# A change to a kernel

A Trainium2 kernel in Tile. Each change is traced through the code before it is run; then its result is given, and at the end why.

## The inputs

From the reference program:

~~~python
D_MODEL = 2048
BATCH = 1
SEQ = 256
DEPTH = 1
CONV_WIDTH = D_MODEL
CONV_K = 3
HEAD_DIM = 128
DILATED_PATTERNS = ((128, 1), (512, 4), (2048, 16))
N_GROUPS = 3
HEADS_PER_GROUP = 8
N_HEADS = N_GROUPS * HEADS_PER_GROUP
ATTN_WIDTH = N_HEADS * HEAD_DIM
ATTN_OUT_WIDTH = HEADS_PER_GROUP * HEAD_DIM
ROT_DIM = HEAD_DIM // 4
ROPE_THETA = 500000.0
BLOCK = 128
D_FF = 5632
FFN_CONV_K = 3
EPS = 1e-6
IN_COLS = 3 * CONV_WIDTH + 3 * ATTN_WIDTH + 2 * D_MODEL
kernel_name = "hybrid_shortconv_dilated_attn_convffn"
_drawn_inputs = setup_inputs
def setup_inputs(seed: int = 0) -> dict:
    key = jax.random.key(seed)
    ks = jax.random.split(key, 16)
    f32 = jnp.float32
    def normal(k, shape, fan_in):
        return jax.random.normal(k, shape, f32) * (fan_in ** -0.5)
    def gain(k, shape):
        return 1.0 + 0.01 * jax.random.normal(k, shape, f32)
    x = jax.random.normal(ks[0], (BATCH, SEQ, D_MODEL), f32)
    offset = jax.random.randint(ks[1], (BATCH, 1), 0, 1024, dtype=jnp.int32)
    positions = offset + jnp.arange(SEQ, dtype=jnp.int32)[None, :]
    return {
        "x": x,
        "positions": positions,
        "mix_norm": gain(ks[2], (DEPTH, D_MODEL)),
        "w_in": normal(ks[3], (DEPTH, D_MODEL, IN_COLS), D_MODEL),
        "conv_mix_w": normal(ks[4], (DEPTH, CONV_K, CONV_WIDTH), CONV_K),
        "w_conv_out": normal(ks[5], (DEPTH, CONV_WIDTH, D_MODEL), CONV_WIDTH),
        "q_norm": gain(ks[6], (DEPTH, HEAD_DIM)),
        "k_norm": gain(ks[7], (DEPTH, HEAD_DIM)),
        "w_attn_out": normal(ks[8], (DEPTH, ATTN_OUT_WIDTH, D_MODEL), ATTN_OUT_WIDTH),
        "w_merge_out": normal(ks[9], (DEPTH, D_MODEL, D_MODEL), D_MODEL),
        "ffn_norm": gain(ks[10], (DEPTH, D_MODEL)),
        "w_up": normal(ks[11], (DEPTH, D_MODEL, 2 * D_FF), D_MODEL),
        "ffn_conv_w": normal(ks[12], (DEPTH, FFN_CONV_K, 2 * D_FF), FFN_CONV_K),
        "w_down": normal(ks[13], (DEPTH, D_FF, D_MODEL), D_FF),
    }
def setup_inputs(seed=0):
    import zlib
    import numpy as np
    out = dict(_drawn_inputs(seed))
    spreads = {}
    factors = {'mix_norm': 5.826, 'q_norm': 8.0, 'k_norm': 8.0, 'ffn_norm': 8.0}
    for name, (base, spread) in spreads.items():
        noise = np.random.default_rng([zlib.crc32(name.encode()), seed]).standard_normal(out[name].shape)
        drawn = base * np.exp(spread * noise) if base else spread * noise
        out[name] = __import__('jax').numpy.asarray(drawn.astype(out[name].dtype))
    for name, factor in factors.items():
        out[name] = (out[name] * factor).astype(out[name].dtype)
    return out
~~~

## The kernel

This version passes the check below.

~~~python
import math
from contextlib import ExitStack
import numpy as np
import concourse.bass as bass
import concourse.tile as tile
from concourse import mybir
from concourse.masks import make_identity
from concourse._compat import with_exitstack
F32 = mybir.dt.float32
F32R = mybir.dt.float32r
I32 = mybir.dt.int32
AF = mybir.ActivationFunctionType
ALU = mybir.AluOpType
AX = mybir.AxisListType
P = 128
D = 2048
S = 256
NT = S // P
KT = D // P
HD = 128
SLOTS = 8
GROUPS = 3
DILATIONS = (1, 4, 16)
SPAN = 128
ATTN_W = GROUPS * SLOTS * HD
FF = 5632
CW = 512
FW = 256
NF = FW // P
ROT = 32
HALF_ROT = 16
THETA = 500000.0
EPS = 1e-6
SCALE = HD ** -0.5
NEG = -3.0e38
COL_CB, COL_CC, COL_CX = 0, D, 2 * D
COL_Q = 3 * D
COL_K = COL_Q + ATTN_W
COL_V = COL_K + ATTN_W
COL_GC = COL_V + ATTN_W
COL_GA = COL_GC + D
K4_BUFS = 24
K2_BUFS = 18
RAW_BUFS = 6
WARM = 7
SPLIT_BUFS = 3
LOAD_AHEAD = 8
SPLIT_AHEAD = 2
def _round_bits(v, bits):
    m, e = math.frexp(v)
    return math.ldexp(round(m * 2 ** bits), e - bits)
@with_exitstack
def hybrid_block(ctx: ExitStack, tc: tile.TileContext, x, positions, mix_norm, w_in, conv_mix_w,
                 w_conv_out, q_norm, k_norm, w_attn_out, w_merge_out, ffn_norm, w_up, ffn_conv_w,
                 w_down, out):
    nc = tc.nc
    PS = bass.MemoryType.PSUM
    cpool = ctx.enter_context(tc.tile_pool(name="consts", bufs=1))
    wpool = ctx.enter_context(tc.tile_pool(name="weights", bufs=1))
    kpool = ctx.enter_context(tc.tile_pool(name="work", bufs=K4_BUFS))
    spool = ctx.enter_context(tc.tile_pool(name="small", bufs=2))
    ps_mm = ctx.enter_context(tc.tile_pool(name="ps_mm", bufs=2, space=PS))
    ps_sc = ctx.enter_context(tc.tile_pool(name="ps_sc", bufs=1, space=PS))
    ps_one = ctx.enter_context(tc.tile_pool(name="ps_one", bufs=2, space=PS))
    def k4(name, dtype=F32):
        return kpool.tile([P, 4 * S], dtype, tag="k4", name=name)
    def k2(name, dtype=F32):
        return kpool.tile([P, 2 * S], dtype, tag="k2", name=name, bufs=K2_BUFS)
    def bank(name):
        return ps_one.tile([P, 512], F32, tag="one", name=name)
    chunks = []
    raws, splits = {}, {}
    issued = {"load": 0, "split": 0}
    def load_to(n):
        while issued["load"] < min(n, len(chunks)):
            i = issued["load"]
            w, r0, kc, c0, cw = chunks[i]
            raws[i] = wpool.tile([P, kc, cw], F32, tag="raw", name="raw", bufs=RAW_BUFS)
            nc.sync.dma_start(raws[i], w[r0:r0 + kc * P, c0:c0 + cw].rearrange("(k p) n -> p k n", p=P))
            issued["load"] += 1
    def split_to(n):
        while issued["split"] < min(n, len(chunks)):
            i = issued["split"]
            load_to(i + 1)
            raw = raws.pop(i)
            hi = wpool.tile(list(raw.shape), F32R, tag="whi", name="whi", bufs=SPLIT_BUFS)
            lo = wpool.tile(list(raw.shape), F32R, tag="wlo", name="wlo", bufs=SPLIT_BUFS)
            last["act"] = nc.scalar.activation(hi, raw, AF.Copy)
            last["dve"] = nc.vector.tensor_tensor(lo, raw, hi.bitcast(F32), op=ALU.subtract)
            splits[i] = (hi, lo)
            issued["split"] += 1
    last = {}
    side = []
    def after(n, fn):
        cur["n"] += 1
        side.append((cur["chunk"] + n, cur["n"], fn))
    cur = {"chunk": 0, "n": 0}
    def pump():
        while True:
            due = sorted(t for t in side if t[0] <= cur["chunk"])
            if not due:
                return
            side.remove(due[0])
            due[0][2]()
    def behind(fn):
        def run():
            with tc.issue_after(last["act"].ins), tc.issue_after(last["dve"].ins):
                fn()
        return run
    def flush_side():
        while side:
            t = min(side)
            side.remove(t)
            t[2]()
    blocks, steps = [], []
    def block(w, c0, r0, kts, mode, src, evac, name, kc=None):
        full, cw = (4, FW) if mode == "F" else (2, CW)
        kc = kc or full
        b = {"kts": kts, "mode": mode, "src": src, "evac": evac, "name": name}
        blocks.append(b)
        for k in range(0, kts, kc):
            steps.append((b, k, kc))
            chunks.append((w, r0 + k * P, kc, c0, cw))
    def interleave(n):
        half = n // 2
        for seq in (steps, chunks):
            head = seq[:n]
            seq[:n] = [head[i // 2 + (i % 2) * half] for i in range(n)]
    def run_blocks():
        for i, (b, k, kc) in enumerate(steps):
            kts, src = b["kts"], b["src"]
            if k == 0:
                b["ps"] = ps_mm.tile([P, 2, 512], F32, tag="mm", name="ps_" + b["name"])
            ps = b["ps"]
            cur["chunk"] = i
            pump()
            load_to(i + LOAD_AHEAD)
            split_to(i + SPLIT_AHEAD)
            hi, lo = splits.pop(i)
            end = k + kc >= kts
            order = [(j, m) for j in range(kc) for m in range(2)]
            if end and b is blocks[-1]:
                order.sort(key=lambda jm: jm[1])
            for j, m in order:
                kt = k + j
                xs = src(kt)
                first, last = kt == 0, kt == kts - 1
                if b["mode"] == "F":
                    w_ = slice(m * P, (m + 1) * P)
                    nc.tensor.matmul(ps[:, m, :], hi[:, j, w_], xs, start=first, stop=False)
                    nc.tensor.matmul(ps[:, m, :S], lo[:, j, w_], xs[:, :S], start=False, stop=last)
                else:
                    sh, sl = xs[:, m * P:(m + 1) * P], xs[:, S + m * P:S + (m + 1) * P]
                    nc.tensor.matmul(ps[:, m, :], sh, hi[:, j, :], start=first, stop=False)
                    nc.tensor.matmul(ps[:, m, :], sh, lo[:, j, :], start=False, stop=False)
                    nc.tensor.matmul(ps[:, m, :], sl, hi[:, j, :], start=False, stop=last)
            if end:
                b["evac"](ps)
    ident = cpool.tile([P, P], F32, name="ident")
    make_identity(nc, ident)
    ones = cpool.tile([P, P], F32, name="ones")
    nc.vector.memset(ones, 1.0)
    warm = ps_sc.tile([P, 4, S], F32, tag="sc", name="warm")
    for i in range(WARM):
        nc.tensor.matmul(warm[:, 0, :P], ones, ones, start=True, stop=True)
    x_v = x.rearrange("b (t p) d -> p (b t) d", p=P)
    def load_x(t_, c, cw):
        v = t_.rearrange("p (t n) -> p t n", t=NT)
        nc.sync.dma_start(v, x_v[:, :, c * cw:(c + 1) * cw])
        return v
    prow = cpool.tile([P, P], F32, name="prow")
    nc.scalar.dma_start(prow[0:16, :], mix_norm.rearrange("l (c p) -> (l c) p", p=P))
    fcw = cpool.tile([88, 3, P], F32, name="fcw")
    gq = cpool.tile([P, HD], F32, name="gq")
    gk = cpool.tile([P, HD], F32, name="gk")
    pos = cpool.tile([P, NT], I32, name="pos")
    cols = cpool.tile([P, 80], F32, name="cols")
    fconv = cpool.tile([P, 3, 88], F32, name="fconv")
    def first_gains():
        tp = bank("tp")
        nc.tensor.transpose(tp[:, :16], prow[0:16, :], ident[0:16, 0:16])
        return nc.vector.tensor_copy(cols[:, 0:16], tp[:, :16])
    prow2 = cpool.tile([64, P], F32, name="prow2")
    def late_params():
        nc.gpsimd.dma_start(prow2[0:16, :], ffn_norm.rearrange("l (c p) -> (l c) p", p=P))
        nc.gpsimd.dma_start(prow2[16:64, :], conv_mix_w.rearrange("l k (c p) -> (l k c) p", p=P))
        nc.gpsimd.dma_start(fcw, ffn_conv_w.rearrange("l k (c p) -> c (l k) p", p=P))
        nc.gpsimd.dma_start(gq, q_norm.to_broadcast([P, HD]))
        nc.gpsimd.dma_start(gk, k_norm.to_broadcast([P, HD]))
        nc.gpsimd.dma_start(pos, positions.rearrange("b (t p) -> p (b t)", p=P))
    def late_cols():
        tq = bank("tp")
        for k in range(3):
            nc.tensor.transpose(tq[:, k * 88:(k + 1) * 88], fcw[:, k, :], ident[0:88, 0:88])
        nc.tensor.transpose(tq[:, 264:328], prow2, ident[0:64, 0:64])
        nc.vector.tensor_copy(fconv.rearrange("p k c -> p (k c)"), tq[:, :264])
        nc.vector.tensor_copy(cols[:, 16:80], tq[:, 264:328])
    def row_squares(xs, ssq, c):
        junk = k2("junk")
        n = xs.shape[2]
        for t in range(NT):
            nc.scalar.activation(junk[:, :n], xs[:, t, :], AF.Square, accum_out=ssq[:, t, c:c + 1])
    def parts(t_):
        return t_.rearrange("p (k h s) -> p k h s", k=2, h=2)
    def transposed(xs, i, gain0, store, name):
        store[i] = k4(name, F32R)
        pv = parts(store[i])
        tp_ = bank("tp")
        for k in range(2):
            for t in range(NT):
                nc.tensor.transpose(tp_[:, k * S + t * P:k * S + (t + 1) * P],
                                    xs[:, t, k * P:(k + 1) * P], ident)
        for k in range(2):
            g = cols[:, gain0 + 2 * i + k:gain0 + 2 * i + k + 1]
            src = tp_[:, k * S:(k + 1) * S]
            h = nc.scalar.activation(pv[:, k, 0, :], src, AF.Copy, scale=g)
            l = nc.vector.scalar_tensor_tensor(pv[:, k, 1, :], src, g, pv.bitcast(F32)[:, k, 0, :],
                                               op0=ALU.mult, op1=ALU.subtract)
        return h, l
    def rms_rows(ssq, name):
        r = cpool.tile([P, NT], F32, name=name)
        rb = cpool.tile([P, S], F32, name=name + "b")
        nc.vector.tensor_reduce(r, ssq, axis=AX.X, op=ALU.add)
        nc.vector.tensor_scalar(r, r, 1.0 / D, EPS, op0=ALU.mult, op1=ALU.add)
        nc.scalar.activation(r, r, AF.Sqrt)
        nc.vector.reciprocal(r, r)
        return r, rb
    def rms_bcast(r, rb):
        dg = spool.tile([P, NT, P], F32, tag="dg", name="dg", bufs=1)
        for t in range(NT):
            nc.vector.tensor_scalar(dg[:, t, :], ident, r[:, t:t + 1], None, op0=ALU.mult)
        tp_ = bank("tp")
        nc.tensor.matmul(tp_[:, :S], ones, dg.rearrange("p t q -> p (t q)"), start=True, stop=True)
        nc.vector.tensor_copy(rb, tp_[:, :S])
    def v2(t_):
        return t_.rearrange("p (f s) -> p f s", f=NF)
    def bc(rb):
        return rb[:, None, :].to_broadcast([P, NF, S])
    def fsum(ps, name):
        a, u = k2(name + "a"), k2(name)
        nc.scalar.activation(v2(a), ps[:, :, S:], AF.Copy)
        nc.vector.tensor_tensor(v2(u), ps[:, :, :S], v2(a), op=ALU.add)
        return u
    def split2(t_, name):
        p4 = k4(name, F32R)
        pv = parts(p4)
        nc.scalar.activation(pv[:, :, 0, :], v2(t_), AF.Copy)
        nc.vector.tensor_tensor(pv[:, :, 1, :], v2(t_), pv.bitcast(F32)[:, :, 0, :], op=ALU.subtract)
        return p4
    def dwconv(u, tap, name):
        y = k2(name)
        uv, yv = v2(u), v2(y)
        for f in range(NF):
            nc.scalar.activation(yv[:, f, :], uv[:, f, :], AF.Copy, scale=tap(2, f))
            nc.vector.scalar_tensor_tensor(yv[:, f, 1:], uv[:, f, :S - 1], tap(1, f), yv[:, f, 1:],
                                           op0=ALU.mult, op1=ALU.add)
            nc.vector.scalar_tensor_tensor(yv[:, f, 2:], uv[:, f, :S - 2], tap(0, f), yv[:, f, 2:],
                                           op0=ALU.mult, op1=ALU.add)
        return y
    def src_of(store, b0=0):
        def src(kt):
            c, k = divmod(kt, 2)
            return store[b0 + c][:, k * 512:(k + 1) * 512]
        return src
    X = [None] * 8
    x_src = src_of(X)
    cy, m1 = [None] * 8, [None] * 8
    keep = {}
    def ev_cc(nb):
        def evac(ps):
            u = fsum(ps, "cc")
            def scaled():
                nc.vector.tensor_tensor(v2(u), v2(u), bc(rb1), op=ALU.mult)
                keep["cc"] = u
            after(4, scaled) if nb == 0 else scaled()
        return evac
    def ev_cx(nb):
        def evac(ps):
            u = fsum(ps, "cx")
            def convolved():
                nc.vector.tensor_tensor(v2(u), v2(u), bc(rb1), op=ALU.mult)
                nc.vector.tensor_tensor(u, u, keep.pop("cc"), op=ALU.mult)
                c = 32 + 2 * nb
                keep["y"] = dwconv(u, lambda k, f: cols[:, c + k * 16 + f:c + k * 16 + f + 1], "cy")
            after(3, convolved) if nb == 0 else convolved()
        return evac
    def ev_cb(nb):
        def evac(ps):
            z = fsum(ps, "cb")
            nc.vector.tensor_tensor(v2(z), v2(z), bc(rb1), op=ALU.mult)
            nc.vector.tensor_tensor(z, z, keep.pop("y"), op=ALU.mult)
            cy[nb] = split2(z, "conv")
        return evac
    def ev_gate(store, nb):
        def evac(ps):
            g = fsum(ps, "gate")
            nc.vector.tensor_tensor(v2(g), v2(g), bc(rb1), op=ALU.mult)
            nc.scalar.activation(g, g, AF.Sigmoid)
            store[nb] = g
        return evac
    gconv, gattn = [None] * 8, [None] * 8
    def ev_conv_out(nb):
        def evac(ps):
            m1[nb] = fsum(ps, "m1")
            nc.vector.tensor_tensor(m1[nb], m1[nb], gconv[nb], op=ALU.mult)
        return evac
    rot = {}
    def rope_tables():
        n = NT * HALF_ROT
        inv = [float(np.float32(THETA ** (-i * (2.0 / ROT)))) for i in range(HALF_ROT)]
        def t(name):
            return spool.tile([P, n], F32, tag=name, name=name, bufs=1)
        posf = cpool.tile([P, NT], F32, name="posf")
        nc.vector.tensor_copy(posf, pos)
        freq = cpool.tile([P, HALF_ROT], F32, name="freq")
        for i in range(HALF_ROT):
            nc.vector.memset(freq[:, i:i + 1], inv[i])
        ang = t("ang")
        for q in range(NT):
            nc.vector.tensor_scalar(ang[:, q * HALF_ROT:(q + 1) * HALF_ROT], freq, posf[:, q:q + 1],
                                    None, op0=ALU.mult)
        MAGIC = 1.5 * 2.0 ** 23
        TWO_PI = 2.0 * math.pi
        def nearest(dst, src, unit):
            nc.vector.tensor_scalar(dst, src, MAGIC * unit, None, op0=ALU.add)
            nc.vector.tensor_scalar(dst, dst, -MAGIC * unit, None, op0=ALU.add)
        def axpy(dst, a, c, b):
            nc.vector.scalar_tensor_tensor(dst, a, c, b, op0=ALU.mult, op1=ALU.add)
        tmp, turns, part = t("tmp"), t("turns"), t("part")
        nc.vector.memset(turns, 0.0)
        for unit in (2.0 ** 20, 2.0 ** 9):
            nearest(part, ang, unit)
            axpy(ang, part, -1.0, ang)
            nc.vector.tensor_scalar(part, part, 1.0 / unit, None, op0=ALU.mult)
            frac = math.fmod(unit / TWO_PI, 1.0)
            frac -= round(frac)
            big = round(frac * 2.0 ** 12) / 2.0 ** 12
            t2 = t("t2")
            nc.vector.tensor_scalar(t2, part, big, None, op0=ALU.mult)
            nearest(tmp, t2, 1.0)
            axpy(t2, tmp, -1.0, t2)
            axpy(t2, part, frac - big, t2)
            nc.vector.tensor_tensor(turns, turns, t2, op=ALU.add)
        c1 = _round_bits(TWO_PI, 12)
        c2 = _round_bits(TWO_PI - c1, 12)
        c3 = TWO_PI - c1 - c2
        def wrap(a):
            nc.vector.tensor_scalar(tmp, a, 1.0 / TWO_PI, None, op0=ALU.mult)
            nearest(tmp, tmp, 1.0)
            for c in (c1, c2, c3):
                axpy(a, tmp, -c, a)
        wrap(ang)
        axpy(ang, turns, TWO_PI, ang)
        wrap(ang)
        nc.vector.tensor_scalar(ang, ang, 3.1415925, -3.1415925, op0=ALU.min, op1=ALU.max)
        sin, hs = t("sin"), t("hs")
        nc.scalar.activation(sin, ang, AF.Sin)
        nc.scalar.activation(hs, ang, AF.Sin, scale=0.5)
        cosd = cpool.tile([P, NT, 2, HALF_ROT], F32, name="cosd")
        sind = cpool.tile([P, NT, 2, HALF_ROT], F32, name="sind")
        nc.vector.tensor_tensor(hs, hs, hs, op=ALU.mult)
        sv, hv = (a.rearrange("p (t i) -> p t i", t=NT) for a in (sin, hs))
        for h in range(2):
            nc.vector.tensor_scalar(cosd[:, :, h, :], hv, -2.0, 1.0, op0=ALU.mult, op1=ALU.add)
            nc.vector.tensor_scalar(sind[:, :, h, :], sv, (-1.0, 1.0)[h], None, op0=ALU.mult)
        rot["cos"], rot["sin"] = cosd, sind
    masks = []
    def make_masks():
        for t in range(NT):
            n = (t + 1) * P
            m = cpool.tile([P, GROUPS, n], F32, name=f"mask{t}")
            d = spool.tile([P, n], I32, tag="maskd", name="maskd", bufs=1)
            nc.gpsimd.iota(d, pattern=[[-1, n]], base=t * P, channel_multiplier=1)
            for g, dil in enumerate(DILATIONS):
                if dil == 1:
                    nc.gpsimd.memset(m[:, g, :], 0.0)
                    nc.gpsimd.affine_select(m[:, g, :], m[:, g, :], pattern=[[1, n]], base=SPAN - t * P,
                                            channel_multiplier=-1, compare_op=ALU.is_ge, fill=NEG)
                else:
                    e = spool.tile([P, n], I32, tag="maske", name="maske", bufs=1)
                    nc.vector.tensor_scalar(e, d, dil - 1, None, op0=ALU.bitwise_and)
                    nc.vector.tensor_scalar(m[:, g, :], e, 0.0, NEG, op0=ALU.not_equal, op1=ALU.mult)
                nc.gpsimd.affine_select(m[:, g, :], m[:, g, :], pattern=[[-1, n]], base=t * P,
                                        channel_multiplier=1, compare_op=ALU.is_ge, fill=NEG)
            masks.append(m)
    qT, kT, vS = {}, {}, {}
    att = [None] * 4
    def ev_qk(store, gain, g, name):
        def evac(ps):
            qs = k4(name + "s").rearrange("p (t n) -> p t n", t=NT)
            for t in range(NT):
                nc.scalar.activation(qs[:, t, :], ps[:, t, :], AF.Copy, scale=r1[:, t:t + 1])
            store[g] = k4(name + "T").rearrange("p (h s) -> p h s", h=4)
            def normed(t):
                q = qs[:, t, :]
                sq = k2(name + "q")
                nc.scalar.activation(sq, q, AF.Square)
                rs = spool.tile([P, 4], F32, tag="rs", name="rs")
                nc.vector.tensor_reduce(rs, sq.rearrange("p (h d) -> p h d", d=HD), axis=AX.X, op=ALU.add)
                nc.vector.tensor_scalar(rs, rs, 1.0 / HD, EPS, op0=ALU.mult, op1=ALU.add)
                nc.scalar.activation(rs, rs, AF.Sqrt)
                nc.vector.reciprocal(rs, rs)
                qh = q.rearrange("p (h d) -> p h d", d=HD)
                nc.vector.tensor_tensor(qh, qh, rs[:, :, None].to_broadcast([P, 4, HD]), op=ALU.mult)
                nc.vector.tensor_tensor(qh, qh, gain[:, None, :].to_broadcast([P, 4, HD]), op=ALU.mult)
                sv = sq[:, :4 * ROT].rearrange("p (h d) -> p h d", d=ROT)
                av = sq[:, 256:256 + 4 * ROT].rearrange("p (h d) -> p h d", d=ROT)
                cb = rot["cos"][:, t].rearrange("p a i -> p (a i)")[:, None, :].to_broadcast([P, 4, ROT])
                for a, b in ((0, 1), (1, 0)):
                    sb = rot["sin"][:, t, a, :][:, None, :].to_broadcast([P, 4, HALF_ROT])
                    nc.vector.tensor_tensor(sv[:, :, a * HALF_ROT:(a + 1) * HALF_ROT],
                                            qh[:, :, b * HALF_ROT:(b + 1) * HALF_ROT], sb, op=ALU.mult)
                nc.vector.tensor_tensor(av, qh[:, :, :ROT], cb, op=ALU.mult)
                nc.vector.tensor_tensor(qh[:, :, :ROT], av, sv, op=ALU.add)
            def turned(t):
                tp_ = bank("tp")
                for h in range(4):
                    nc.tensor.transpose(tp_[:, h * P:(h + 1) * P], qs[:, t, h * HD:(h + 1) * HD], ident)
                nc.scalar.copy(store[g][:, :, t * P:(t + 1) * P], tp_.rearrange("p (h s) -> p h s", h=4))
            for t in range(NT):
                after(1 + t, lambda t=t: normed(t))
                after(5 + t, lambda t=t: turned(t))
        return evac
    def ev_v(g):
        def evac(ps):
            vS[g] = k4("v").rearrange("p (t n) -> p t n", t=NT)
            for t in range(NT):
                nc.scalar.activation(vS[g][:, t, :], ps[:, t, :], AF.Copy, scale=r1[:, t:t + 1])
        return evac
    def attend(half, s, t, ctxt):
        n = (t + 1) * P
        blocks_ = [(g, kb) for g in range(GROUPS) for kb in range(t + 1)]
        nb = len(blocks_)
        def scores():
            if s % 2 == 0 and t == 0:
                att[half * 2 + s // 2] = k4("att", F32R)
            sc = ps_sc.tile([P, 4, S], F32, tag="sc", name="sc")
            for g in range(GROUPS):
                nc.tensor.matmul(sc[:, g, :n], qT[g][:, s, t * P:(t + 1) * P], kT[g][:, s, :n],
                                 start=True, stop=True)
            sm = spool.tile([P, GROUPS, n], F32, tag=f"sm{t}", name="sm", bufs=1)
            mx = spool.tile([P, 4], F32, tag="mx", name="mx")
            nc.vector.tensor_tensor(sm, sc[:, :GROUPS, :n], masks[t], op=ALU.add)
            nc.vector.tensor_reduce(mx[:, 0:1], sm, axis=AX.XY, op=ALU.max)
            nc.vector.tensor_scalar(mx[:, 1:2], mx[:, 0:1], -SCALE, None, op0=ALU.mult)
            nc.scalar.activation(sm, sm, AF.Exp, bias=mx[:, 1:2], scale=SCALE, accum_out=mx[:, 2:3])
            nc.vector.reciprocal(mx[:, 3:4], mx[:, 2:3])
            nc.vector.tensor_scalar(sm, sm, mx[:, 3:4], None, op0=ALU.mult)
            ctxt["sm"] = sm
        def turned():
            sm = ctxt["sm"]
            pT = spool.tile([P, nb, P], F32, tag=f"pT{t}", name="pT", bufs=1)
            for b0 in range(0, nb, 3):
                tp_ = bank("tp")
                for i, (g, kb) in enumerate(blocks_[b0:b0 + 3]):
                    nc.tensor.transpose(tp_[:, i * P:(i + 1) * P], sm[:, g, kb * P:(kb + 1) * P], ident)
                eng = nc.vector.tensor_copy if b0 else nc.scalar.copy
                eng(pT[:, b0:b0 + 3, :].rearrange("p b q -> p (b q)"), tp_[:, :3 * P])
            ctxt["pT"] = pT
        def values():
            pT, pv = ctxt["pT"], bank("pv")
            for i, (g, kb) in enumerate(blocks_):
                nc.tensor.matmul(pv[:, :P], vS[g][:, kb, s * HD:(s + 1) * HD], pT[:, i, :],
                                 start=i == 0, stop=i == nb - 1)
            av = parts(att[half * 2 + s // 2])
            o = slice(t * P, (t + 1) * P)
            nc.scalar.activation(av[:, s % 2, 0, o], pv[:, :P], AF.Copy)
            nc.vector.tensor_tensor(av[:, s % 2, 1, o], pv[:, :P], av.bitcast(F32)[:, s % 2, 0, o],
                                    op=ALU.subtract)
        return scores, turned, values
    def ev_attention(half, evac0):
        def evac(ps):
            evac0(ps)
            n = KT // 2 - 2
            for s in range(4):
                for t in range(NT):
                    for d, fn in zip((0, 3, 6), attend(half, s, t, {})):
                        after(n + d, fn)
                    n += 1 + t
        return evac
    mg = [None] * 8
    def ev_attn_out(nb):
        def evac(ps):
            z = fsum(ps, "mz")
            nc.vector.tensor_tensor(z, z, gattn[nb], op=ALU.mult)
            nc.vector.tensor_tensor(z, z, m1[nb], op=ALU.add)
            mg[nb] = split2(z, "mg")
        return evac
    x2, H2 = [None] * 4, [None] * 8
    ssq2 = cpool.tile([P, NT, 4], F32, name="ssq2")
    norm2 = {}
    def ev_merge(nb):
        def evac(ps):
            x2[nb] = load_x(k4("x2"), nb, CW)
            nc.vector.tensor_tensor(x2[nb], ps, x2[nb], op=ALU.add)
            for half in range(2):
                after(half, lambda half=half: transposed(x2[nb][:, :, half * 2 * P:(half + 1) * 2 * P],
                                                         2 * nb + half, 16, H2, "h2"))
            row_squares(x2[nb], ssq2, nb)
            if nb == 3:
                norm2["r"], norm2["rb"] = rms_rows(ssq2, "r2")
                after(3, lambda: rms_bcast(norm2["r"], norm2["rb"]))
        return evac
    act = {}
    def ev_up(b, is_val):
        def evac(ps):
            u = fsum(ps, "up")
            nc.vector.tensor_tensor(v2(u), v2(u), bc(norm2["rb"]), op=ALU.mult)
            c = b * 2 + (44 if is_val else 0)
            y = dwconv(u, lambda k, f: fconv[:, k, c + f:c + f + 1], "upc")
            if is_val:
                nc.vector.tensor_tensor(y, y, keep.pop("silu"), op=ALU.mult)
                act[b] = split2(y, "act")
            else:
                nc.scalar.activation(y, y, AF.Silu)
                keep["silu"] = y
        return evac
    out_v = out.rearrange("b (t p) d -> p (b t) d", p=P)
    def ev_down(nb, last):
        def evac(ps):
            if not last:
                nc.vector.tensor_tensor(x2[nb], ps, x2[nb], op=ALU.add)
                return
            for t in range(NT):
                nc.vector.tensor_tensor(x2[nb][:, t], ps[:, t], x2[nb][:, t], op=ALU.add)
                nc.sync.dma_start(out_v[:, t, nb * CW:(nb + 1) * CW], x2[nb][:, t])
        return evac
    W_in, W_co, W_ao, W_mo, W_up, W_dn = (w[0] for w in (w_in, w_conv_out, w_attn_out, w_merge_out, w_up, w_down))
    for nb in range(8):
        block(W_in, COL_CC + nb * FW, 0, KT, "F", x_src, ev_cc(nb), "cc", 4 if nb else 2)
        block(W_in, COL_CX + nb * FW, 0, KT, "F", x_src, ev_cx(nb), "cx", 4 if nb else 2)
        block(W_in, COL_CB + nb * FW, 0, KT, "F", x_src, ev_cb(nb), "cb")
    cy_src = src_of(cy)
    for nb in range(8):
        block(W_in, COL_GC + nb * FW, 0, KT, "F", x_src, ev_gate(gconv, nb), "gc")
        block(W_co, nb * FW, 0, KT, "F", cy_src, ev_conv_out(nb), "co")
    for half in range(2):
        for g in range(GROUPS):
            c = (g * SLOTS + half * 4) * HD
            block(W_in, COL_Q + c, 0, KT, "T", x_src, ev_qk(qT, gq, g, "q"), "q")
            block(W_in, COL_K + c, 0, KT, "T", x_src, ev_qk(kT, gk, g, "k"), "k")
        for g in range(GROUPS):
            c = (g * SLOTS + half * 4) * HD
            ev = ev_v(g)
            if g == GROUPS - 2:
                ev = ev_attention(half, ev)
            block(W_in, COL_V + c, 0, KT, "T", x_src, ev, "v")
        for nb in range(4 * half, 4 * half + 4):
            block(W_in, COL_GA + nb * FW, 0, KT, "F", x_src, ev_gate(gattn, nb), "ga")
    at_src = src_of(att)
    for nb in range(8):
        block(W_ao, nb * FW, 0, SLOTS, "F", at_src, ev_attn_out(nb), "ao")
    m_src = src_of(mg)
    for nb in range(4):
        block(W_mo, nb * CW, 0, KT, "T", m_src, ev_merge(nb), "mo")
    h_src = src_of(H2)
    NB = FF // FW
    for b0, b1 in ((0, NB // 2), (NB // 2, NB)):
        for b in range(b0, b1):
            block(W_up, b * FW, 0, KT, "F", h_src, ev_up(b, False), "ug")
            block(W_up, FF + b * FW, 0, KT, "F", h_src, ev_up(b, True), "uv")
        a_src = src_of(act, b0)
        for nb in range(4):
            block(W_dn, nb * CW, b0 * FW, 2 * (b1 - b0), "T", a_src, ev_down(nb, b1 == NB), "dn")
    interleave(2 * KT // 2)
    ssq1 = cpool.tile([P, NT, 8], F32, name="ssq1")
    xt = []
    for i in range(8):
        xt.append(load_x(k2("x"), i, FW))
        if i < 3:
            load_to(2 * i + 2)
    r1 = rb1 = None
    def rms_first():
        nonlocal r1, rb1
        r1, rb1 = rms_rows(ssq1, "r1")
    with tc.issue_after(first_gains().ins):
        split_to(1)
    h0, l0 = transposed(xt[0], 0, 0, X, "xT")
    with tc.issue_after(h0.ins), tc.issue_after(l0.ins):
        split_to(2)
    for i in range(8):
        if i:
            after(2 * i - 1, lambda i=i: transposed(xt[i], i, 0, X, "xT"))
        after(2 * i + 2, behind(lambda i=i: row_squares(xt[i], ssq1, i)))
    after(6, behind(late_params))
    after(16, rms_first)
    after(18, lambda: rms_bcast(r1, rb1))
    after(18, late_cols)
    after(40, behind(rope_tables))
    after(50, behind(make_masks))
    run_blocks()
    flush_side()
_INS = ["x", "positions", "mix_norm", "w_in", "conv_mix_w", "w_conv_out", "q_norm", "k_norm",
        "w_attn_out", "w_merge_out", "ffn_norm", "w_up", "ffn_conv_w", "w_down"]
def kernel(**inputs):
    import concourse.bacc as _bacc
    from concourse.bass_utils import run_bass_kernel_spmd as _run
    nc = _bacc.Bacc("TRN2", target_bir_lowering=False, num_devices=1)
    arrays, args = {}, []
    for name in _INS:
        a = np.ascontiguousarray(inputs[name])
        arrays[f"in_{name}"] = a
        args.append(nc.dram_tensor(f"in_{name}", a.shape, mybir.dt.from_np(a.dtype), kind="ExternalInput").ap())
    o = nc.dram_tensor("out_0", (1, S, D), F32, kind="ExternalOutput").ap()
    with tile.TileContext(nc) as tc:
        hybrid_block(tc, *args, o)
    r = _run(nc, [arrays], core_ids=[0])
    return r.results[0]["out_0"]
~~~

## The check

Each version is built for the chip and then run in the instruction-level simulator with its race detector on. The run must end, and the outputs must be finite and agree with the reference within bounds. A version can fail by a data race, a semaphore race, a deadlock, NaN or inf, wrong values, a read of memory that it has not written, or a refusal by the build. The simulator fills memory that was never written with NaN and refuses most reads of bytes that still belong to an earlier tile. Tile gives a tile its slot at its first write; tiles of one tag take their slots in the order in which the code first writes them, while other ready work may be reordered; a deadlock over slots is found when the kernel is built.

## Change 1, to the kernel above

~~~diff
--- before.py
+++ after.py
@@ -39,7 +39,7 @@
 COL_V = COL_K + ATTN_W
 COL_GC = COL_V + ATTN_W
 COL_GA = COL_GC + D
-K4_BUFS = 24
+K4_BUFS = 22
 K2_BUFS = 18
 RAW_BUFS = 6
 WARM = 7
~~~

### Trace

1. The diff has one hunk: `K4_BUFS = 24` becomes `K4_BUFS = 22`. It is the `bufs` of `kpool`, so it alters the slot count of tag `k4`, whose tiles are `[P, 4 * S]` at 4 bytes, 4096 bytes per partition. `k2` passes its own `bufs=K2_BUFS`; the PSUM pools, semaphores, shapes and indices are untouched. SBUF use falls by 8 KiB per partition, so no space question arises.

2. The makers of `k4` tiles are: `transposed` (X and H2), `split2` (conv, mg, act), `ev_qk` (`qs` and the T store), `ev_v`, `scores` (`att`) and `ev_merge` (`x2`). The question is how many are live at once in each phase, against 22.

3. Convolution phase. X holds 8 tiles, read by `x_src` until the last "ga" block. `cy[nb] = split2(z, "conv")` adds 8, read by the "co" blocks. That makes 16, which fits in 22.

4. Attention, half 0. A "T" block has 16/2 = 8 chunks. `qs` ends with `after(5 + t, ...)`, at most 6 chunks past the evacuation, and the next evacuation is 8 chunks on, so one `qs` is live at a time. The tiles are X 8, qT 3, kT 3, v 3, `att` 2, or 19.

5. Does half 0 overlap half 1? `ev_attention` sits on v of g = 1, with n = 6 first. The last pair is s = 3, t = 1: n = 6 + 9 + 1 = 16, and values come at 16 + 6 = 22. Behind that block stand 8 chunks of v and 4 * 4 = 16 of "ga", 24 in all. The attention is therefore issued before half 1's first q. Half 1 reaches X 8 + first `att` 2 + 9 + second `att` 2 = 21. The last `qs` is gone before v of g = 0 is evacuated. 21 of 22 fits, by one slot.

6. Output and merge. "ao" has `att` 4 and mg up to 8, which is 12, with X and the q, k, v tiles finished. In "mo", mg 8 is read until the last block. At the evacuation of nb = 3 there are x2 4 and H2 6, which makes 18; the last two H2 tiles bring at most 20 if mg were still held. This fits.

7. Feed-forward, first half: NB = 5632/256 = 22, so b runs 0 to 10. `x2[nb]` is read by `ev_down` for both halves, so all 4 stay. H2 is read through `h_src` by the "ug" and "uv" blocks of b = 11 to 21 too, so all 8 stay. Each `act[b] = split2(y, "act")` adds one `k4` tile. First trip b = 0: 13 live. Middle trip b = 5: 18. b = 9: 12 + 10 = 22, every slot taken. b = 10 asks for a 23rd.

8. Can any of the 22 be released before act[10] is written?
 - act[0] is read by all four "dn" blocks, since `a_src = src_of(act, b0)` and each covers `2 * (b1 - b0)` = 22 k-tiles. Its last reader is dn nb = 3, at kt 0 and 1.
 - The "dn" result tiles come from `ps_mm`, tag "mm", with `bufs=2`. The tile of nb = 2 needs the one of nb = 0 or of nb = 1 evacuated, and nb = 3 comes after nb = 2. nb = 0 and nb = 1 both end on kt 20 and 21, which read act[10].
 - H2 needs the "uv" block of b = 21, whose "mm" tile is first written after those of "dn".
 - x2 needs the second "dn" pass, which is later still.

9. Might reordering save it? Tiles of one tag take slots in code order, both in `k4` and in "mm", so nothing behind dn nb = 2 in "mm" can get past. act[10] waits for a slot; each slot's last reader waits, through `ps_mm`, for act[10]. The cycle is closed on every schedule. With 24 slots the same peak of 23 fitted, so the constant was near its minimum.

10. Weighing: the earlier phases peak at 21 and hold; data, ordering and space are otherwise unchanged. The one fault is the demand of 8 + 4 + 11 = 23 slots against 22, and it is certain. The forecast is a deadlock over `k4` slots at the write of act[10], likely to be found when the kernel is built.

Verdict before the run: it deadlocks (chance of passing: 2 in 100).

### Result

The version deadlocked.

~~~text
DeadlockException: Deadlock detected!
Tile act_12043 (needed by I-12044, InstActivation from kernel.py::247) is waiting for a slot of tag 'k4' of pool 'work' (bufs=22); all of that tag's slots are held by act_10180, act_10387, act_10594, act_10801, act_11008, act_11215, act_11422, act_11629, act_11836, act_9973, h2_9225, h2_9235, h2_9396, h2_9406, h2_9567, h2_9577, h2_9744, h2_9754, x2_9218, x2_9389, x2_9560, x2_9731.
Tile whi_12449 (needed by I-12451, InstActivation from kernel.py::88) is waiting for a slot of tag 'whi' (without tag= or offset=, a tile's tag is its name) of pool 'weights' (bufs=3); all of that tag's slots are held by whi_12211, whi_12411, whi_12429.
Tile ps_dn_12446 (needed by I-12453, InstMatmult from kernel.py::154) is waiting for a slot of tag 'mm' of pool 'ps_mm' (bufs=2); all of that tag's slots are held by ps_dn_12046, ps_dn_12246.
Tile raw_12447 (needed by I-12448, InstDMACopy from kernel.py::79) is waiting for a slot of tag 'raw' (without tag= or offset=, a tile's tag is its name) of pool 'weights' (bufs=6); all of that tag's slots are held by raw_12337, raw_12355, raw_12373, raw_12391, raw_12409, raw_12427.
If the tiles on a line above must be live at the same time, raise bufs= for their tag or give some of them another tag.
  line 605, in kernel: with tile.TileContext(nc) as tc:
~~~

## Trying a fix

Steps 7 and 8 found this fault. The message shows it: tag `k4` with bufs=22 is held by ten act, eight h2 and four x2 tiles while act_12043 waits, and ps_dn_12046 and ps_dn_12246 hold both `mm` slots. A pass over fewer act tiles keeps the 22.

~~~diff
--- before.py
+++ after.py
@@ -556,5 +556,5 @@
     h_src = src_of(H2)
     NB = FF // FW
-    for b0, b1 in ((0, NB // 2), (NB // 2, NB)):
+    for b0, b1 in ((0, 8), (8, 15), (15, NB)):
         for b in range(b0, b1):
             block(W_up, b * FW, 0, KT, "F", h_src, ev_up(b, False), "ug")
~~~

Passes of 8, 7 and 7 act tiles need at most 4 + 8 + 8 = 20 `k4` slots for one pass, so every act tile of a pass is written before its dn blocks must finish. Later acts wait only on earlier dn reads. Each pass has 16 or 14 k-tiles, whole in chunks of 2, and only b1 == NB stores. The new risk is a changed fp32 addition order into x2, which is small; attention's 21 still fits. Chance of passing: 93 in 100.

The patched version passed the check.

The run confirms that passes of 8, 7 and 7 `act` tiles complete the build with `K4_BUFS = 22`, with outputs inside the check's bounds; it was not run on a chip. The patch cures the fault and keeps the whole change. It gives up the two-pass sum: four more "dn" blocks make a third addition into each `x2`. The 8 and 15 are fixed numbers chosen for NB = 22; for another NB, no pass before the last may hold more than 10 `act` tiles, since `H2` and `x2` hold 12 of the 22 slots.

## Why change 1 failed

The trace explains the cycle. The rule that decides it is that slots of one tag go out in the code's order of first writes and stay taken until the last reader; "The check" gives the order and the message names the holders. Before the change, 24 slots left one to spare over the peak of 23, and nothing else protected these lines. A shorter pass lowers that peak itself.

On a chip. The build stops while the instructions are being ordered, so no program exists and nothing reaches a chip.

The trace in hindsight. The forecast was right. Steps 7 to 9 decided it: every slot taken at b = 9, a 23rd tile asked for at b = 10, and no escape through the two "mm" slots. The build found the deadlock, as step 10 held likely. The patched version passed with the same 22 slots, which bears out that the earlier phases fit and that the length of a feed-forward pass set the peak.

To carry over. When a shared tag's `bufs` is lowered, count for each phase the tiles of that tag that still have a later reader, and check whether the reader that would free one itself waits, directly or through another tag such as the PSUM pool's, for the tile asking for the slot.
